# A change to a kernel

A Trainium2 kernel in raw Bass. Each change is traced through the code before it is run; then its result is given, and at the end why.

## The inputs

From the reference program:

~~~python
D_MODEL = 1024
BATCH = 1
SEQ = 256
DEPTH = 2
DEC_BATCH = 8
DEC_SEQ = 8
PAST_LEN = 256
PAGE_SIZE = 128
N_EVEN = (DEPTH + 1) // 2
N_ODD = DEPTH // 2
A_HEADS = 8
A_KV_HEADS = 2
A_HEAD_DIM = D_MODEL // 16
A_WIDTH = A_HEADS * A_HEAD_DIM
ROT_DIM = A_HEAD_DIM // 4
ROPE_THETA = 500000.0
IDX_HEADS = 4
IDX_DIM = A_HEAD_DIM
TOPK_MAX = 256
Q_BLOCK = 128
RET_HEADS = 4
RET_HEAD_DIM = D_MODEL // 8
RET_WIDTH = RET_HEADS * RET_HEAD_DIM
RET_THETA = 10000.0
RET_CHUNK = 128
D_RNN = D_MODEL
RG_BLOCKS = 8
RG_BLOCK_W = D_RNN // RG_BLOCKS
CONV_W = 4
RG_C = 8.0
D_FF = 128 * ((8 * D_MODEL // 3 + 127) // 128)
EPS = 1e-6
N_MOD = 9
EVEN_SIZES = (A_WIDTH, A_KV_HEADS * A_HEAD_DIM, A_KV_HEADS * A_HEAD_DIM, IDX_HEADS * IDX_DIM, IDX_HEADS, IDX_DIM,
              RET_WIDTH, RET_WIDTH, RET_WIDTH, RET_WIDTH)
P_EVEN = sum(EVEN_SIZES)
kernel_name = 'hybrid_dsa_retention_rglru_step'
~~~

The reference program's inputs, by name, type and shape:

~~~text
x_prompt: float32 [1, 256, 1024]
x_sample: float32 [8, 8, 1024]
cache_k: float32 [1, 20, 128, 2, 64]
cache_v: float32 [1, 20, 128, 2, 64]
cache_kidx: float32 [1, 20, 128, 64]
state_ret: float32 [1, 8, 4, 128, 128]
state_conv: float32 [1, 8, 3, 1024]
state_rglru: float32 [1, 8, 1024]
page_table: int32 [8, 2]
c_prompt: float32 [1, 1024]
c_sample: float32 [8, 1024]
w_ada: float32 [2, 1024, 9216]
b_ada: float32 [2, 9216]
g_pre: float32 [2, 3, 1024]
g_post: float32 [2, 3, 1024]
w_ffn_gate: float32 [2, 2, 1024, 2816]
w_ffn_up: float32 [2, 2, 1024, 2816]
w_ffn_down: float32 [2, 2, 2816, 1024]
w_in_even: float32 [1, 1024, 3140]
w_out_even: float32 [1, 1024, 1024]
w_in_odd: float32 [1, 1024, 2048]
w_out_odd: float32 [1, 1024, 1024]
conv_w: float32 [1, 4, 1024]
conv_b: float32 [1, 1024]
w_rg_a: float32 [1, 8, 128, 128]
b_rg_a: float32 [1, 1024]
w_rg_x: float32 [1, 8, 128, 128]
b_rg_x: float32 [1, 1024]
rg_lambda: float32 [1, 1024]
~~~

## The kernel

This version passes the check below. Parts that the changes do not touch are left out, as marked.

~~~python
from contextlib import ExitStack
import numpy as np
import concourse.bass as bass
from concourse import mybir
P = 128
F32 = mybir.dt.float32
F32R = mybir.dt.float32r
I32 = mybir.dt.int32
ALU = mybir.AluOpType
ACT = mybir.ActivationFunctionType
AX = mybir.AxisListType.X
D = 1024
KC = D // P
PTOK = 256
NB, NT = 8, 8
STOK = NB * NT
TOK = PTOK + STOK
NCOND = 1 + NB
# ... lines 19 to 23 left out
ADA_COLS = 256
# ... lines 25 to 32 left out
NH, NKV = 8, 2
NR = NH // NKV
NIH = 4
RH = 4
TOPK_P = 64
TOPK_S = 66
KEYS_S = PAST + STOK
# ... lines 40 to 58 left out
OUT_TILES = KC // 2
ODD_IN_TILES = KC
W_BASE = {}
_n = 0
for _stage, _count in (("gate0", FC), ("down0", 2 * KC), ("even_in", EVEN_IN_TILES),
                       ("even_out", OUT_TILES), ("gate1", FC), ("down1", 2 * KC),
                       ("gate2", FC), ("down2", 2 * KC), ("odd_in", ODD_IN_TILES),
                       ("odd_out", OUT_TILES), ("gate3", FC), ("down3", 2 * KC)):
    W_BASE[_stage] = _n
# ... lines 68 to 72 left out
def into(stage, others=0):
    return [(stage, "root", EXTRA), (stage, "spread", KC - EXTRA + others)]
ADA_PLAN += into("even_in")
# ... lines 76 to 79 left out
ADA_PLAN += into("gate1", 2)
ADA_PLAN += [("gate1", 9, 6)]
ADA_PLAN += into("gate2", 2)
ADA_PLAN += [("gate2", 9, 6)]
ADA_PLAN += into("odd_in", 2)
ADA_PLAN += [("odd_tail", 9, 6), ("odd_tail", 12, 3), ("odd_tail", 15, 5)]
ADA_PLAN += into("gate3")
# ... lines 87 to 94 left out
def at_pieces(stage, i):
    return ADA_PIECES.get((stage, i), ())
# ... lines 97 to 102 stand in the diff
    return ADA_TURNS.get((stage, i), ()) if isinstance(i, int) else ()
EXTRA_STAGES = ("even_in", "gate1", "gate2", "odd_in", "gate3")
EXTRA_AT = {p: (stage, q) for stage in EXTRA_STAGES for q, p in enumerate(ADA_PIECES[stage, "root"])}
A_RANK = {p: r for r, p in enumerate(p for p in range(KC * A_UNITS)
                                     if p not in EXTRA_AT and p not in set(pieces_of("attention")))}
A_HELD = {r: p for p, r in A_RANK.items()}
# ... lines 109 to 118 stand in the diff
NTC = len(TC)
WIDE = 64
class Steps:
    def __init__(self, eng, sem):
        self.eng, self.sem, self.n = eng, sem, 0
# ... lines 124 to 127 left out
    def wait(self, at=None):
# ... lines 129 to 141 left out
def build(nc, t):
    with ExitStack() as ctx:
        sems = {}
        def sem(name):
            if name not in sems:
                sems[name] = ctx.enter_context(nc.semaphore(name))
            return sems[name]
# ... lines 149 to 172 left out
        w_raw = sb("w_raw", [P, 2, 2048])
# ... lines 174 to 179 left out
        w_hi = [sb(f"w_hi{s}", [P, 2048], F32R) for s in range(2)]
        w_lo = [sb(f"w_lo{s}", [P, 2048], F32R) for s in range(2)]
# ... lines 182 to 214 left out
        ps = ctx.enter_context(nc.psum_tensor("ps", [P, 8, 512], F32))
        B_ADA, B_MOD, B_STAT = (4, 7), 5, 6
        def phase():
            stack = ExitStack()
            return stack, lambda name, shape, dt=F32: stack.enter_context(nc.sbuf_tensor(name, shape, dt))
# ... lines 220 to 225 stand in the diff
        mid_hi = pb("mid_hi", [P, FC, TOK], F32R)
        mid_lo = pb("mid_lo", [P, FC, TOK], F32R)
# ... lines 228 to 236 stand in the diff
        sqx = pb("sqx", [P, KC, TOK])
        front = pb("front", [P, FRONT_OWN, 8 * ADA_COLS])
        stack.close()
        stack, pb = phase()
# ... lines 241 to 247 left out
        sel_x = pb("sel_x", [P, 2, STOK])
        hmask = pb("hmask", [P, NIH])
# ... lines 250 to 261 left out
        qdec = pb("qdec", [P, RH, P + STOK])
        dec_p = pb("dec_p", [P, RH, P])
        dec_s = pb("dec_s", [STOK, RH, STOK])
        kdec = pb("kdec", [P, 2, RH])
# ... lines 266 to 269 left out
        stack, pb = phase()
# ... lines 271 to 275 left out
        out_hi = under.enter_context(nc.sbuf_tensor("out_hi", [P, KC, TOK], F32R))
        out_lo = under.enter_context(nc.sbuf_tensor("out_lo", [P, KC, TOK], F32R))
# ... lines 278 to 291 left out
        gtmp = f
        w_landed = [[sem(f"w_landed{s}{h}") for h in range(2)] for s in range(2)]
# ... lines 294 to 299 stand in the diff
        piece_landed = [sem(f"piece_landed{s}") for s in range(N_LENT)]
        a_used = sem("a_used")
# ... lines 302 to 308 left out
        mid_high = sem("mid_high")
        mid_ready = sem("mid_ready")
# ... lines 311 to 346 left out
        def halves(width):
            return slice(0, 1024), slice(1024, width)
# ... lines 349 to 379 left out
        even_in_dma, even_const = sem("even_in_dma"), sem("even_const")
# ... lines 381 to 424 left out
        def lent(q):
            if q >= LENT:
                return a_raw[:, A_SLOTS - 1, :] if q == LENT else lent_x[:, :]
            cols = slice(1024 * (q % 2), 1024 * (q % 2 + 1))
            return w_raw[:, q // 2, cols] if q < 4 else (lent_hi, lent_lo)[q // 2 - 2][:, cols]
# ... lines 430 to 432 left out
            first = 2 * c % A_SLOTS
            return a_raw[:, first:first + 2, :].rearrange("p a n -> p (a n)")
# ... lines 435 to 444 stand in the diff
            low_ahead(gp, stage, 0)
            for k in range(2, KC):
                samples(gp, stage, k)
        def extra_load(gp, stage):
            if stage == "gate1":
                gp.wait_ge(xn_ready, 8 * (PREP["even_out"] + 1))
                gp.wait_ge(kvo_stored, 16 * 3)
            else:
                gp.wait_ge(w_used, CR + XN_LAST[stage])
# ... lines 454 to 458 left out
        def small_loads(gp):
# ... lines 460 to 464 left out
            for dst, src in ((g_post[:, :, :], t["g_post"]), (pages[:, :], t["pages"]), (lam[:, :], t["lam"])):
                gp.dma_start(dst, src).then_inc(late_in, 16)
# ... lines 467 to 470 left out
        def extra_slot(stage, q):
            return (ex_out if stage == "gate1" else ex_xn)[:, q, :]
        XN_LAST = {"even_in": W_BASE["gate0"] + FC, "gate2": W_BASE["gate1"] + FC, "odd_in": W_BASE["gate2"] + FC,
                   "gate3": W_BASE["odd_in"] + ODD_IN_TILES}
# ... lines 475 to 486 left out
        def gp_even(gp):
            gp.wait_ge(xn_ready, 8 * (PREP["even_in"] + 1))
# ... lines 489 to 510 left out
        def even_constants(sp_):
            sp_.wait_ge(w_used, CR + W_BASE["even_in"])
# ... lines 513 to 521 stand in the diff
            gp.wait_ge(s2_ready, h + 1)
            gp.dma_start(t["ret_p"][h], s2[:, h, :]).then_inc(st_stored, 16)
            gp.wait_ge(st_ready, h + 1)
            gp.dma_start(t["ret_s"][:, h].rearrange("b d v -> d b v"), state_of(h)).then_inc(st_stored, 16)
        def pe_even(pe, three_passes, w_half, two_tiles, ada_pieces, ada_transpose):
            base = W_BASE["even_in"]
            def block_of(n, b, bank, slot_, h):
                w_half(n, h)
                pe.wait_ge(p_evac, PB + b - 3)
                for k in range(KC):
                    last = three_passes(ps[:, bank, 0:TOK], slot_, (h * KC + k) * P, xn_hi[:, k, :],
# ... lines 533 to 535 left out
                last.then_inc(half_used if h == 0 and b < EVEN_BLOCKS - 1 else w_used, 1)
# ... lines 537 to 559 left out
            def after(b):
# ... lines 561 to 565 left out
                elif b == 12:
                    pe.wait_ge(even_in_dma, 16 * EVEN_DMAS)
                    pe.wait_ge(even_const, 16 * EVEN_CONSTS)
# ... lines 569 to 590 left out
            two_tiles("even_in", True)
# ... lines 592 to 755 left out
        def act_even(act, steps, split_w, n_half, ada_copy):
            base = W_BASE["even_in"]
            def evacuate(t_, j, b, kinds):
                if t_:
                    split_w(base + t_ + 1, (base + j + 1) % 2, HALF_TILE if t_ + 2 == EVEN_IN_TILES else 2048)
                for h in range(len(kinds)):
                    if h == 0 and len(kinds) == 2:
                        act.wait_ge(half_used, t_ + 1)
                    else:
                        act.wait_ge(w_used, CR + base + t_ + 1)
# ... lines 766 to 771 left out
                    if b + h == B_KI:
                        for to in (0, HD):
                            act.activation(proj[to:to + HD, B_KI, :], ps[0:HD, 2 * j + h, 0:TOK], ACT.Copy)
                        act.activation(proj[0:32, B_WI, :], ps[HD:HD + 32, 2 * j + h, 0:TOK], ACT.Copy).then_inc(p_evac, 1)
# ... lines 776 to 781 left out
            for b in range(0, EVEN_BLOCKS, 2):
# ... lines 783 to 786 left out
                if b == 10:
# ... lines 788 to 793 left out
                    act.activation(vtok[0:STOK, 2, :], ps[0:STOK, 6, 2 * P:3 * P], ACT.Copy).then_inc(vw_ready, 1)
# ... lines 795 to 801 left out
            def spread(h):
# ... lines 803 to 807 left out
                act.activation(kt[0:STOK, 2, :], ps[0:STOK, 0, 2 * P:3 * P], ACT.Copy,
                               scale=kdec[0:STOK, 1, h:h + 1]).then_inc(kt_ready, 1)
# ... lines 810 to 828 left out
            act.wait_ge(even_const, 16 * EVEN_CONSTS)
            act.wait_ge(sp_e, 1)
            act.activation(sp[1][:, :], sp[0][:, :], ACT.Exp, scale=-1.0).then_inc(sp_x, 1)
            for h in range(RH):
# ... lines 833 to 837 left out
                act.activation(s1[:, :], ps[:, 2, 0:P], ACT.Copy).then_inc(s1_ready, 1)
                turned(2 * h)
                act.wait_ge(xs_done, h + 1)
                act.activation(xs[:, :, :], ps[:, 0:2, 0:P], ACT.Copy).then_inc(xs_ready, 1)
# ... lines 842 to 847 left out
                else:
                    act.wait_ge(rep_done, 1)
                    act.activation(bias_r[:, :, :], ps[:, 0:2, 0:KEYS_S], ACT.Copy).then_inc(rep_ready, 1)
# ... lines 851 to 862 left out
            for i, k in enumerate(EVEN_OUT_ORDER):
                act.wait_ge(o_ready, min(i, RH) + 1)
                act.activation(xn_hi[:, k, :], f[:, k, :], ACT.Copy).then_inc(xn_high, 1)
        def rectify(act, x_):
# ... lines 867 to 869 left out
            if x_ < 3:
                bank = (4, 6, 4)[x_]
                dst, src = relu[:, x_ % 2, :].rearrange("p (r n) -> p r n", r=2), ps[:, bank:bank + 2, 0:2 * P]
            else:
                dst, src = relu[:, x_ % 2, 0:KEYS_S], ps[:, x_ + 3, 0:KEYS_S]
            act.activation(dst, src, ACT.Relu, scale=HD ** -0.5).then_inc(relu_ready, 1)
        def dve_even(dve, steps, split_w, softplus_start, ada_bias):
            base = W_BASE["even_in"]
            def rotate_halves(b, par):
                dve.wait_ge(p_evac, PB + b + 1)
                src = proj[:, b, :]
# ... lines 881 to 884 left out
                dve.tensor_tensor(src, src, rope_b[:, par, :], ALU.add).then_inc(rope_done, 1)
            def rotate(b, par):
                dve.wait_ge(p_evac, PB + b + 1)
                src = proj[:, b, :]
# ... lines 889 to 893 left out
                dve.tensor_tensor(src, src, rope_b[:, par, :], ALU.add).then_inc(rope_done, 1)
# ... lines 895 to 921 left out
            for b in range(0, EVEN_BLOCKS, 2):
# ... lines 923 to 933 left out
                if b == 8:
# ... lines 935 to 947 left out
                    dve.wait_ge(even_const, 16 * EVEN_CONSTS)
# ... lines 949 to 1032 left out
            def leave(u):
# ... lines 1034 to 1038 left out
                for g in range(NKV):
                    rows = slice(HD * g, HD * (g + 1))
                    src = ps[rows, 7, :].rearrange("p (b g r t) -> p g b r t", b=NB, g=NKV, r=NR)
# ... lines 1042 to 1081 left out
            def low(i, k):
                dve.wait_ge(xn_high, 8 * PREP["even_out"] + i + 1)
                dve.tensor_tensor(xn_lo[:, k, :], f[:, k, :], xn_hi[:, k, :].bitcast(F32), ALU.subtract)\
                   .then_inc(xn_ready, 1)
# ... lines 1086 to 1110 left out
        def odd_constants(sp_):
            sp_.wait_ge(w_used, CR + W_BASE["odd_in"])
            sp_.wait_ge(moments_done, SUB["down2"] + 1)
            for dst, src in ((cst[:, :, :, :], t["conv_state"]), (cw[:, :, :], t["conv_w"]), (cb[:, :, :], t["conv_b"]),
                             (brg[:, :, :], t["b_rg"]), (h0[:, :, :], t["h0"]), (wrg[:, :, :], t["w_rg"])):
                sp_.dma_start(dst, src).then_inc(odd_in_dma, 16)
# ... lines 1117 to 1123 left out
        def pe_odd(pe, three_passes, w_half, two_tiles, ada_pieces, ada_transpose):
            base = W_BASE["odd_in"]
            def block_of(q):
# ... lines 1127 to 1132 left out
                last.then_inc(half_used if h == 0 else w_used, 1)
# ... lines 1134 to 1153 left out
        def act_odd(act, steps, split_w, n_half, ada_copy):
# ... lines 1155 to 1166 left out
            def multiplied(q):
# ... lines 1168 to 1170 left out
                else:
                    act.wait_ge(w_used, CR + base + c + 1)
# ... lines 1173 to 1242 left out
            def high(k):
                act.wait_ge(y_ready, k + 1)
                act.activation(out_hi[:, k, :], f[:, k, :], ACT.Copy).then_inc(xn_high, 1)
# ... lines 1246 to 1255 left out
        def dve_odd(dve, steps, split_w, ada_bias):
# ... lines 1257 to 1340 left out
            def low(k):
                dve.wait_ge(xn_high, 8 * PREP["odd_out"] + k + 1)
                dve.tensor_tensor(out_lo[:, k, :], f[:, k, :], out_hi[:, k, :].bitcast(F32), ALU.subtract)\
                   .then_inc(xn_ready, 1)
# ... lines 1345 to 1377 left out
        def _(sp_):
            def load_w(src, tile, n, width=2048, only=(0, 1)):
                s = slot(n)
                for h in only:
                    cols = halves(width)[h]
                    if not (isinstance(n, int) and n < 2):
                        sp_.wait_ge(w_split, CR + 2 * n + h - 3)
                    sp_.dma_start(w_raw[:, s, cols], row(src, tile)[:, cols]).then_inc(w_landed[s][h], 16)
            def load_front(c):
                sp_.dma_start(front_slot(c), row(t["front"], c)).then_inc(piece_landed[c], 16)
# ... lines 1388 to 1393 left out
            sp_.dma_start(cT[:, :, :], t["cT"]).then_inc(c_in, 16)
# ... lines 1395 to 1401 left out
            def gate_loads(ff):
# ... lines 1403 to 1409 left out
                gate_loops(sp_, ff, body)
            def down_loads(ff):
# ... lines 1412 to 1416 left out
                down_loops(sp_, ff, body)
            def proj_loads(stage, first_tile, tiles):
                for i in tiles:
                    half = stage == "even_in" and i == EVEN_IN_TILES - 1
                    load_w(t["pj"], first_tile + i, W_BASE[stage] + i, HALF_TILE if half else 2048)
            def lent_load(n):
                q = lent_of(n)
                sp_.dma_start(lent(q), row(t["ada"], lent_pieces[n] - 2 * KC)).then_inc(piece_landed[q], 16)
            def lent_loads():
                for n in range(2, len(lent_pieces)):
                    q = lent_of(n)
                    if n >= N_LENT:
                        sp_.wait_ge(a_used, lent_pieces[n - N_LENT] + 1)
                    elif q < 4:
                        sp_.wait_ge(w_split, CR + 2 * (W_BASE["even_out"] + q // 2))
                    elif q == 4:
                        sp_.wait_ge(w_used, CR + W_BASE["even_out"])
                    lent_load(n)
                sp_.wait_ge(a_used, lent_pieces[-1] + 1)
            lent_pieces = pieces_of("attention")
            gate_loads(0)
# ... lines 1438 to 1444 stand in the diff
            proj_loads("even_in", 0, range(8, EVEN_IN_TILES))
            proj_loads("even_out", EVEN_IN_TILES, range(1))
            lent_loads()
            proj_loads("even_out", EVEN_IN_TILES, range(1, OUT_TILES))
# ... lines 1449 to 1452 left out
            proj_loads("odd_in", EVEN_IN_TILES + OUT_TILES, range(2))
            odd_constants(sp_)
            proj_loads("odd_in", EVEN_IN_TILES + OUT_TILES, range(2, ODD_IN_TILES))
            proj_loads("odd_out", EVEN_IN_TILES + OUT_TILES + ODD_IN_TILES, range(OUT_TILES))
            gate_loads(3)
            down_loads(3)
            def store_y(k, done, count):
                sp_.wait_ge(done, count)
                sp_.dma_start(t["y"][k], x[:, k, :]).then_inc(out_done, 16)
# ... lines 1462 to 1467 left out
            store_y(6, x_ready, 8 * 5 + 3)
            store_y(7, x_ready, 8 * 5 + 4)
# ... lines 1470 to 1480 stand in the diff
                w_half(W_BASE[stage], 0)
                w_half(W_BASE[stage], 1)
                for i, k in enumerate(EVEN_OUT_ORDER if stage == "even_out" else range(KC)):
# ... lines 1484 to 1486 left out
                    for b in range(2):
                        last = three_passes(ps[:, banks[b], 0:TOK], s, (b * KC + k) * P, xn_hi[:, k, :],
# ... lines 1489 to 1491 left out
                return last
# ... lines 1493 to 1508 stand in the diff
                        last.then_inc(w_used, 1)
            def ada_pieces(stage, i, part=slice(None)):
                for p in at_pieces(stage, i)[part]:
                    u, k = divmod(p, KC)
                    if stage == "attention":
# ... lines 1514 to 1517 left out
                        out, cols = 4, slice(0, ADA_COLS)
                    elif p in EXTRA_AT:
# ... lines 1520 to 1526 left out
                    if stage != "attention":
                        if k == 0 and u >= 2:
                            pe.wait_ge(row_ready, u - 1)
                        out, cols = B_ADA[u % 2], slice(0, ADA_COLS)
                    for g in range(4):
                        last = pe.matmul(ps[32 * g:32 * (g + 1), out, cols], c32[:, k, :],
# ... lines 1533 to 1554 left out
            def front_stage():
                n = W_BASE["gate0"]
                def tile(y_, k):
# ... lines 1558 to 1564 left out
                    if k == KC - 1:
                        last.then_inc(w_used, 1)
# ... lines 1567 to 1627 left out
            def stat_last(stage):
                def old(k):
                    pe.matmul(ps[:, PE_ADDS[k], 0:TOK], ident[:, :], x[:, k, :], start=True, stop=False)
                def grown(k):
                    pe.wait_ge(y_grown, k + 1 + k % 2)
                    pe.matmul(ps[:, PE_ADDS[k], 0:TOK], ident[:, :], f[:, k, :], start=False, stop=True).then_inc(y_sum, 1)
# ... lines 1634 to 1673 left out
            def gate_up(ff):
                stage = f"gate{ff}"
                def body(i, first=False):
# ... lines 1677 to 1683 left out
                    for j in range(2):
# ... lines 1685 to 1693 left out
                        last.then_inc(w_used, 1)
                        ada_transpose(stage, 2 * i + j)
                gate_loops(pe, ff, body)
            def down(ff):
                stage = f"down{ff}"
                pe.wait_ge(mid_ready, FC * (ff + 1) - 1)
                def body(i, end=False):
                    for m in range(2):
# ... lines 1702 to 1705 left out
                        for h in range(2):
# ... lines 1707 to 1718 left out
                            last.then_inc(w_used, 1)
# ... lines 1720 to 1722 left out
            def out_projection(stage):
                first, hi, lo = 2, xn_hi, xn_lo
                pe.wait_ge(y_evac, CR + 8 * SUB[stage])
                if stage == "odd_out":
                    first, hi, lo = 4, out_hi, out_lo
                    two_tiles(stage, True)
                    ada_transpose(stage, 0)
                else:
                    both_blocks(stage, W_BASE[stage] % 2, OUT_BANKS[stage][0:2]).then_inc(w_used, 1)
                for q in range(first, KC):
# ... lines 1733 to 1736 left out
                    for k in range(KC):
                        last = three_passes(ps[:, OUT_BANKS[stage][q], 0:TOK], n % 2, (h * KC + k) * P, hi[:, k, :],
                                            lo[:, k, :], k == 0, k == KC - 1)
                    last.then_inc(half_used if h == 0 else w_used, 1)
            pe.sem_inc(w_used, CR)
# ... lines 1742 to 1746 left out
            stats("down0", "even_in")
            pe_even(pe, three_passes, w_half, two_tiles, ada_pieces, ada_transpose)
            out_projection("even_out")
            stats("even_out", "gate1")
            gate_up(1)
            down(1)
            stats("down1", "gate2")
# ... lines 1754 to 1756 left out
            pe_odd(pe, three_passes, w_half, two_tiles, ada_pieces, ada_transpose)
            out_projection("odd_out")
            stats("odd_out", "gate3")
            gate_up(3)
            down(3)
            stat_last("down3")
        @block.scalar
# ... lines 1764 to 1776 stand in the diff
            def ada_copy(*units):
                for u in units:
                    act.wait_ge(a_used, KC * (u + 1))
                    if u >= A_ROWS:
# ... lines 1781 to 1788 stand in the diff
            def root_front():
                act.wait_ge(stat_done, 1)
                act.activation(rms3[:, :], ps[0:TN, B_YSUM, 0:WIDE * NTC:WIDE], ACT.Sqrt, bias=eps[0:TN, 0:1]).then_inc(rms_ready, 1)
            def root_x(prep):
                act.wait_ge(mean_ready, PNORM[prep])
                act.activation(rms3[:, :], mean_x[:, :], ACT.Sqrt, bias=eps[0:TN, 0:1]).then_inc(rms_ready, 1)
# ... lines 1795 to 1803 stand in the diff
                    act.activation(sqx[:, k, :], x[:, k, :], ACT.Square).then_inc(sqx_ready, 1)
            def modulated(sub, k):
# ... lines 1806 to 1811 left out
                act.activation(xn_hi[:, k, :], f[:, k, :], ACT.Copy).then_inc(xn_high, 1)
            def modulate(prep):
                sub = PNORM[prep]
# ... lines 1815 to 1817 left out
            def front_stage():
                def copied(c):
# ... lines 1820 to 1822 left out
                    act.activation(ada_row[:, c % A_ROWS, :], ps[:, B_ADA[c % 2], 0:ADA_COLS], ACT.Copy)\
# ... lines 1824 to 1828 left out
                split_w(0, 0, only=(0,))
                chunk(0)
                split_w(0, 0, only=(1,))
# ... lines 1832 to 1834 left out
                split_w(1, 1)
# ... lines 1836 to 1841 left out
            def gate_up(ff):
                stage = f"gate{ff}"
                def body(i, first=False):
                    for j in range(2):
                        n, p = W_BASE[stage] + 2 * i + j, FC * ff + 2 * i + j
# ... lines 1847 to 1854 stand in the diff
                        if not (first and j == 0):
                            ada_copy(*turns(stage, 2 * i + j))
                        act.wait_ge(w_used, CR + n + 1)
                        act.wait_ge(gu_free, CR + p - 1)
                        act.activation(sil[:, j, :], ps[:, 2 * j, 0:TOK], ACT.Silu).then_inc(sil_ready, 1)
                        if first and j == 0:
                            split_w(n + 2, n % 2, only=(1,))
                        act.wait_ge(gu_free, CR + p + 1)
                        act.activation(at(mid_hi, 2 * i + j), hbuf[:, j, :], ACT.Copy).then_inc(mid_high, 1)
                gate_loops(act, ff, body)
            def leave(stage, q, b, m):
# ... lines 1866 to 1869 left out
                act.activation(at(f, m)[:, 0:PTOK], ps[:, bank, 0:PTOK], ACT.Copy,
# ... lines 1871 to 1879 left out
            def down(ff):
                stage = f"down{ff}"
                act.wait_ge(coef_ready, 2 * SUB[stage] + 2)
                def body(i, last=False):
                    for m in range(2):
                        for h in range(2):
                            j = 2 * m + h
                            if not (last and ff == N_FFN - 1 and j == 3):
                                n_half[0] = (W_BASE[stage] + j + 1) // 2 + 2 * i
                                split_w(W_BASE[stage] + 4 * i + j + 1, (W_BASE[stage] + j + 1) % 2,
                                        2048 if last and j == 3 else HFC * P)
                            if h == 0 and ff < N_FFN - 1 and 2 * i + m:
                                square_f(stage, 2 * i + m - 1)
# ... lines 1893 to 1898 stand in the diff
            def out_projection(stage, done):
                for i in range(OUT_TILES):
                    n, q = W_BASE[stage] + i, 8 * SUB[stage] + 2 * i
                    if i == 1 and stage == "odd_out":
                        split_w(n + 1, (n + 1) % 2, only=(1,))
                    elif i or stage == "even_out":
                        split_w(n + 1, (n + 1) % 2)
# ... lines 1906 to 1911 left out
                    act.wait_ge(half_used, done + i + 1)
                    leave(stage, q, 0, 2 * i)
# ... lines 1914 to 1919 stand in the diff
            steps = Steps(act, act_step)
            for s_, v in ((mid_high, CR), (p_evac, PB), (row_ready, 2)):
# ... lines 1922 to 1932 left out
            roots("down0", "even_in")
            modulate("even_in")
            act_even(act, steps, split_w, n_half, ada_copy)
            out_projection("even_out", EVEN_IN_TILES)
            roots("even_out", "gate1")
            modulate("gate1")
            gate_up(1)
            down(1)
            roots("down1", "gate2")
            modulate("gate2")
# ... lines 1943 to 1946 left out
            act_odd(act, steps, split_w, n_half, ada_copy)
            out_projection("odd_out", EVEN_IN_TILES + OUT_TILES + ODD_IN_TILES)
            roots("odd_out", "gate3")
            modulate("gate3")
# ... lines 1951 to 1954 left out
            for i, (k, bank) in enumerate(PE_ADDS.items()):
                act.wait_ge(y_sum, i + 1)
                act.activation(x[:, k, :], ps[:, bank, 0:TOK], ACT.Copy).then_inc(y_added, 1)
        @block.vector
        def _(dve):
            def split_w(n, s, width=2048, only=(0, 1)):
                for h in only:
                    cols = halves(width)[h]
                    dve.wait_ge(w_high, 2 * n + h + 1)
                    dve.tensor_tensor(w_lo[s][:, cols], w_raw[:, s, cols], w_hi[s][:, cols].bitcast(F32),
                                      ALU.subtract).then_inc(w_split, 1)
            def ada_bias(stage, i):
                units = turns(stage, i)
                if units:
                    dve.wait_ge(sel_done, units[-1] + 1)
                for y_, u in enumerate(units):
                    dst, bias = modT[:, KC * u:KC * (u + 1), :], b_ada[:, KC * u:KC * (u + 1)]
                    if stage == "attention":
                        src = ps[:, B_MOD, 8 * y_ * NCOND:8 * (y_ + 1) * NCOND].rearrange("p (c g n) -> p c g n", c=2, g=4)
                    else:
                        src = ps[:, B_MOD, 2 * P * y_:2 * P * (y_ + 1)].rearrange("p (c g n) -> p c g n", c=2, g=4)
                        src = src[:, :, :, 0:NCOND]
                    dve.tensor_tensor(dst.rearrange("p (g c) n -> p c g n", g=4),
                                      src,
# ... lines 1979 to 1993 left out
            def mod_units(sub, which):
# ... lines 1995 to 2000 stand in the diff
            def mean_square(stage, prep):
# ... lines 2002 to 2020 left out
            def normed(prep, stage=None):
                j, sub = PREP[prep], PNORM[prep]
                def low(k):
                    dve.wait_ge(xn_high, 8 * j + k + 1)
                    dve.tensor_tensor(xn_lo[:, k, :], f[:, k, :], xn_hi[:, k, :].bitcast(F32), ALU.subtract)\
                       .then_inc(xn_ready, 1)
                def scaled(k):
                    dve.wait_ge(x_ready, 8 * (sub - 1) + k + 1)
                    dve.tensor_tensor(f[:, k, :], x[:, k, :], ps[:, B_RX, 0:TOK], ALU.mult).then_inc(xr_ready, 1)
# ... lines 2030 to 2039 left out
                def late_chunks():
                    residual(2)
                    scaled(2)
                    low(1)
# ... lines 2044 to 2065 stand in the diff
                def grown(*ks):
                    for k in ks:
                        grow(k)
                dve.wait_ge(r_ready, y_stat(stage))
                grown(0, 1, 2)
                mean_square(stage, prep)
                grown(3)
                invert(x_stat(prep), rx3)
                grown(4)
                residual(0, 1)
                dve.wait_ge(r_ready, x_stat(prep))
                scaled(0)
                sample_scale(0)
                sample_shift(0)
                scaled(1)
                sample_scale(1)
                sample_shift(1)
                low(0)
                late_chunks()
            def gate_up(ff):
                stage = f"gate{ff}"
                def body(i, first=False):
                    for j in range(2):
                        n, p = W_BASE[stage] + 2 * i + j, FC * ff + 2 * i + j
                        if first and j == 0:
                            split_w(n + 2, n % 2, only=(0,))
                        elif not first:
                            split_w(n + 1, (W_BASE[stage] + j + 1) % 2)
# ... lines 2094 to 2100 left out
                        dve.tensor_tensor(at(mid_lo, 2 * i + j), hbuf[:, j, :],
                                          at(mid_hi, 2 * i + j).bitcast(F32), ALU.subtract).then_inc(mid_ready, 1)
# ... lines 2103 to 2149 left out
            def down(ff):
# ... lines 2151 to 2154 left out
                def body(i, last=False):
                    for m in range(2):
                        for h in range(2):
                            j = 2 * m + h
                            if not (last and ff == N_FFN - 1 and j == 3):
                                split_w(W_BASE[stage] + 4 * i + j + 1, (W_BASE[stage] + j + 1) % 2,
                                        2048 if last and j == 3 else HFC * P)
                            if h == 0 and ff < N_FFN - 1 and 2 * i + m:
# ... lines 2163 to 2168 stand in the diff
                        else:
                            leave(stage, 8 * SUB[stage] + 2 * i + m, m, 2 * i + m)
                        ada_bias(stage, 2 * i + m)
                down_loops(dve, ff, body)
            def out_projection(stage, done):
                gate_factors(SUB[stage])
                for i in range(OUT_TILES):
                    n = W_BASE[stage] + i
                    if i == 1 and stage == "odd_out":
                        split_w(n + 1, (n + 1) % 2, only=(1,))
                    elif i or stage == "even_out":
                        split_w(n + 1, (n + 1) % 2, only=(0,) if i == OUT_TILES - 1 else (0, 1))
# ... lines 2181 to 2184 left out
                    if i == 0 and stage == "odd_out":
                        split_w(n + 2, n % 2, only=(0,))
                    if i == 1:
# ... lines 2188 to 2193 stand in the diff
            def sum_squares():
                added = {}
                for k in range(2, KC):
# ... lines 2197 to 2200 left out
                    both = dve.tensor_tensor(sqx[:, r, :], sqx[:, r, :], sqx[:, k, :], ALU.add)
                    if k < KC - 2:
                        added[k] = steps.did(both)
                    else:
                        both.then_inc(sqx_added, 1)
            def front_stage():
                def scaled(k):
                    dve.tensor_tensor(f[:, k, :], x[:, k, :], ps[:, B_RY, 0:TOK], ALU.mult).then_inc(xr_ready, 1)
# ... lines 2209 to 2223 left out
                def low(k):
                    dve.wait_ge(xn_high, k + 1)
                    dve.tensor_tensor(xn_lo[:, k, :], f[:, k, :], xn_hi[:, k, :].bitcast(F32), ALU.subtract)\
                       .then_inc(xn_ready, 1)
# ... lines 2228 to 2322 left out
            def add_out(k, grown):
                dve.wait_ge(y_grown, grown)
# ... lines 2325 to 2402 left out
def lay_out(a):
# ... lines 2404 to 2423 left out
    cols = []
# ... lines 2425 to 2438 left out
    cols = r(D, D) + r(0, D)
# ... lines 2440 to 2483 left out
~~~

## The check

Each version is built for the chip and then run in the instruction-level simulator with its race detector on. The run must end, and the outputs must be finite and agree with the reference within bounds. A version can fail by a data race, a semaphore race, a deadlock, NaN or inf, wrong values, a read of memory that it has not written, or a refusal by the build. The simulator fills memory that was never written with NaN and refuses most reads of bytes that still belong to an earlier tile.

## Change 1, to the kernel above

~~~diff
--- before.py
+++ after.py
@@ -97,6 +97,18 @@
 ADA_TURNS = {("gate0", 8): [2], ("gate0", 16): [3], ("down0", 2): [4],
              ("attention", 0): [5, 6, 7, 8, 9], ("gate1", 0): [10], ("gate1", 13): [11], ("gate2", 0): [12],
              ("gate2", 13): [13], ("odd_tail", 0): [14], ("odd_out", 0): [15, 16], ("gate3", 0): [17]}
+HALF_AHEAD = {"even_in": 1, "gate1": 2, "gate2": 3, "gate3": 4}
+BY_TWO = [(0, 0), (1, 0), (0, 1), (1, 1)]
+for _k in range(2, KC):
+    BY_TWO += [(0, _k), (1, _k), (2, _k - 2), (3, _k - 2)]
+BY_TWO += [(2, 6), (3, 6), (2, 7), (3, 7)]
+BY_THREE = [(q, k) for k in range(5) for q in range(3)]
+for _k in range(5, KC):
+    BY_THREE += [(3, _k - 5)] + [(q, _k) for q in range(3)]
+BY_THREE += [(3, k) for k in range(3, KC)]
+OUT_ORDER = [(q, k) for k in range(3) for q in range(2)]
+OUT_ORDER += [(q, k - 3 * (q // 2)) for k in range(3, KC) for q in range(4)]
+OUT_ORDER += [(q, k) for k in range(5, KC) for q in (2, 3)]
 A_ROWS = 6
 FRONT_OWN = 5
 def turns(stage, i):
@@ -109,10 +121,6 @@
 EVEN_OUT_ORDER = [4, 5, 6, 7, 0, 1, 2, 3]
 PE_ADDS = {0: 3, 1: 4, 3: 7, 5: 5}
 PARTNER = list(range(8, 16)) + list(range(8)) + list(range(16, 32))
-RAMP_ORDER = [(q, k) for k in range(5) for q in range(3)] + [(3, 0)] + [(q, 5) for q in range(3)]
-RAMP_ORDER += [(3, k) for k in range(1, 5)] + [(q, k) for k in (6, 7) for q in range(3)] + [(3, k) for k in (5, 6, 7)]
-OUT_RAMP = [(q, k) for k in range(3) for q in range(2)]
-OUT_RAMP += [(q, k - 3 * (q // 2)) for k in range(3, KC) for q in range(4)] + [(q, k) for k in range(5, KC) for q in (2, 3)]
 CR = 2
 TN = 107
 TC = (0, TN, TOK - TN)
@@ -220,6 +228,8 @@
         def moment_buffers(name, pb):
             return {"xf_sum": pb("xf_sum_" + name, [P, TOK])[:, :], "ff_sum": pb("ff_sum_" + name, [P, TOK])[:, :],
                     "xf": pb("xf_" + name, [P, TOK])[:, :], "ff": pb("ff_" + name, [P, 2, TOK])[:, :, :]}
+        def half_of_tile(prep):
+            return half_out if prep in ("gate1", "gate3") else half_down
         def sums_of(stage):
             return sums_down if stage.startswith("down") else sums_out
         stack, pb = phase()
@@ -228,9 +238,11 @@
         sil = pb("sil", [P, 2, TOK])
         hbuf = pb("hbuf", [P, 2, TOK])
         sums_down = moment_buffers("d", pb)
+        half_down = [pb("half_hi_d", [P, 1024], F32R), pb("half_lo_d", [P, 1024], F32R)]
         stack.close()
         stack, pb = phase()
         sums_out = moment_buffers("o", pb)
+        half_out = [pb("half_hi_o", [P, 1024], F32R), pb("half_lo_o", [P, 1024], F32R)]
         ex_out = pb("ex_out", [P, EXTRA, 4 * ADA_COLS])
         stack.close()
         stack, pb = phase()
@@ -294,6 +306,7 @@
         w_high = sem("w_high")
         w_split = sem("w_split")
         w_used = sem("w_used")
+        half_high, half_split = sem("half_high"), sem("half_split")
         fr_row, fr_sel, fr_mod = sem("fr_row"), sem("fr_sel"), sem("fr_mod")
         a_landed = [sem(f"a_landed{s}") for s in range(A_SLOTS)]
         ex_landed = [sem(f"ex_landed{q}") for q in range(EXTRA)]
@@ -435,10 +448,13 @@
         def low_ahead(gp, stage, h):
             n = W_BASE[stage] + 1
             cols = halves(2048)[h]
-            gp.wait_ge(w_high, 2 * n + h + 1)
-            gp.wait_ge(w_split, CR + 2 * n + h)
+            both = 2 if stage in HALF_AHEAD else 1
+            gp.wait_ge(w_high, 2 * n + both)
+            gp.wait_ge(w_split, CR + 2 * n)
+            if stage in HALF_AHEAD:
+                gp.wait_ge(half_split, HALF_AHEAD[stage])
             gp.tensor_tensor(w_lo[n % 2][:, cols], w_raw[:, n % 2, cols], w_hi[n % 2][:, cols].bitcast(F32),
-                             ALU.subtract).then_inc(w_split, 1)
+                             ALU.subtract).then_inc(w_split, both)
         def boundary(gp, stage, loaded=0):
             ada_load(gp, ADA_PIECES[stage, "spread"][loaded:])
             extra_load(gp, stage)
@@ -513,9 +529,11 @@
             sp_.wait_ge(moments_done, SUB["down0"] + 1)
             for dst, src in ((bias_p[:, :, :], t["bias_p"]), (bias_s[:, :], t["bias_s"]),
                              (rep_s[:, :, :], t["rep_s"]), (sel_s[:, :, :], t["sel_s"]),
-                             (sel_x[:, :, :], t["sel_x"]),
-                             (hmask[:, :], t["hmask"]), (dec_p[:, :, :], t["dec_p"]),
-                             (qdec[:, :, :], t["qdec"]), (kdec[:, :, :], t["kdec"]),
+                             (sel_x[:, :, :], t["sel_x"]), (hmask[:, :], t["hmask"])):
+                sp_.dma_start(dst, src).then_inc(even_const, 16)
+        def decay_constants(sp_):
+            sp_.wait_ge(w_used, CR + W_BASE["even_in"] + 2)
+            for dst, src in ((dec_p[:, :, :], t["dec_p"]), (qdec[:, :, :], t["qdec"]), (kdec[:, :, :], t["kdec"]),
                              (bmask[:, :], t["bmask"]), (dec_s[:, :, :], t["dec_s"])):
                 sp_.dma_start(dst, src).then_inc(even_const, 16)
         def store_states(gp, h):
@@ -1438,7 +1456,9 @@
             down_loads(0)
             proj_loads("even_in", 0, range(2))
             even_constants(sp_)
-            proj_loads("even_in", 0, range(2, 8))
+            proj_loads("even_in", 0, range(2, 6))
+            decay_constants(sp_)
+            proj_loads("even_in", 0, range(6, 8))
             sp_.wait_ge(a_used, lent_pieces[0])
             for n in range(2):
                 lent_load(n)
@@ -1470,11 +1490,12 @@
             sp_.wait_ge(out_done, 16 * KC)
         @block.tensor
         def _(pe):
-            def three_passes(out, s, w_at, xhi, xlo, start, stop):
-                hi = w_hi[s][:, w_at:w_at + P]
+            def three_passes(out, s, w_at, xhi, xlo, start, stop, ahead=None):
+                parts = ahead or (w_hi[s], w_lo[s])
+                hi = parts[0][:, w_at:w_at + P]
                 pe.matmul(out, hi, xhi, start=start, stop=False)
                 pe.matmul(out, hi, xlo, start=False, stop=False)
-                return pe.matmul(out, w_lo[s][:, w_at:w_at + P], xhi, start=False, stop=stop)
+                return pe.matmul(out, parts[1][:, w_at:w_at + P], xhi, start=False, stop=stop)
             def w_half(n, h):
                 pe.wait_ge(w_split, CR + 2 * n + h + 1)
             def both_blocks(stage, s, banks):
@@ -1493,16 +1514,20 @@
             def two_tiles(stage, signal_half=False):
                 n = W_BASE[stage]
                 hi, lo = (out_hi, out_lo) if stage == "odd_out" else (xn_hi, xn_lo)
-                for q, k in (OUT_RAMP if stage == "odd_out" else RAMP_ORDER):
+                order = OUT_ORDER if stage == "odd_out" else BY_THREE if stage in HALF_AHEAD else BY_TWO
+                for q, k in order:
                     y_, b = divmod(q, 2)
+                    ahead = q == 3 and stage in HALF_AHEAD
                     if k == 0 and b == 0 and stage == "odd_out":
                         pe.wait_ge(o_evac, 2 * KC - 2 + 2 * y_)
                     if q == 0:
                         pe.wait_ge(xn_ready, 8 * PREP[stage] + k + 1)
-                    if k == 0:
+                    if k == 0 and ahead:
+                        pe.wait_ge(half_split, HALF_AHEAD[stage])
+                    elif k == 0:
                         w_half(n + y_, b)
-                    last = three_passes(ps[:, q, 0:TOK], (n + y_) % 2, (b * KC + k) * P, hi[:, k, :],
-                                        lo[:, k, :], k == 0, k == KC - 1)
+                    last = three_passes(ps[:, q, 0:TOK], (n + y_) % 2, (b * KC * (not ahead) + k) * P, hi[:, k, :],
+                                        lo[:, k, :], k == 0, k == KC - 1, half_of_tile(stage) if ahead else None)
                     if k == KC - 1 and b == 0 and signal_half:
                         last.then_inc(half_used, 1)
                     elif k == KC - 1 and b == 1:
@@ -1764,13 +1789,13 @@
         def _(act):
             def sqrt_table():
                 act.activation(warm[:, :], eps[:, :], ACT.Sqrt)
-            def split_w(n, s, width=2048, only=(0, 1), used=True):
+            def split_w(n, s, width=2048, only=(0, 1), used=True, count=1):
                 if used:
                     act.wait_ge(w_used, CR + n - 1)
                 for h in only:
                     cols = halves(width)[h]
                     act.wait_ge(w_landed[s][h], 16 * (half_of(n) + 1))
-                    act.activation(w_hi[s][:, cols], w_raw[:, s, cols], ACT.Copy).then_inc(w_high, 1)
+                    act.activation(w_hi[s][:, cols], w_raw[:, s, cols], ACT.Copy).then_inc(w_high, count)
             def half_of(n):
                 return n // 2 if isinstance(n, int) else n_half[0]
             n_half = [0]
@@ -1781,8 +1806,12 @@
                         act.wait_ge(sel_done, u - A_ROWS + 1)
                     src = ps[:, 4, 0:ADA_COLS] if 6 <= u < 10 else ps[:, B_ADA[u % 2], 0:ADA_COLS]
                     act.activation(ada_row[:, u % A_ROWS, :], src, ACT.Copy).then_inc(row_ready, 1)
-            def ahead(stage, only=(0, 1)):
-                split_w(W_BASE[stage] + 1, (W_BASE[stage] + 1) % 2, only=only)
+            def ahead(stage, only=(0, 1), count=1):
+                split_w(W_BASE[stage] + 1, (W_BASE[stage] + 1) % 2, only=only, count=count)
+            def half_ahead(prep):
+                n = W_BASE[prep] + 1
+                act.wait_ge(w_landed[n % 2][1], 16 * (n // 2 + 1))
+                act.activation(half_of_tile(prep)[0][:, :], w_raw[:, n % 2, halves(2048)[1]], ACT.Copy).then_inc(half_high, 1)
             def root_y(stage):
                 act.wait_ge(stat_done, SUB[stage] + 2)
                 act.activation(rms3[:, :], ps[0:TN, B_YSUM, 0:WIDE * NTC:WIDE], ACT.Sqrt, bias=eps[0:TN, 0:1]).then_inc(rms_ready, 1)
@@ -1795,9 +1824,10 @@
             def roots(stage, prep):
                 root_y(stage)
                 square_f(stage, KC - 1)
-                ahead(prep, (0,))
+                ahead(prep, (0,), 2 if prep in HALF_AHEAD else 1)
                 root_x(prep)
-                ahead(prep, (1,))
+                if prep not in HALF_AHEAD:
+                    ahead(prep, (1,))
             def squares_x(prep):
                 for k in range(KC):
                     act.wait_ge(x_in[2 * k // KC], 16)
@@ -1847,8 +1877,8 @@
                         if first and j == 0:
                             if ff:
                                 act.activation(warm[:, :], eps[:, :], ACT.Silu)
+                            ada_copy(*turns(stage, 0))
                             split_w(n + 2, n % 2, only=(0,))
-                            ada_copy(*turns(stage, 0))
                         elif not first:
                             n_half[0] = (W_BASE[stage] + j + 1) // 2 + i
                             split_w(n + 1, (W_BASE[stage] + j + 1) % 2)
@@ -1893,6 +1923,8 @@
                         ada_copy(*turns(stage, 2 * i + m))
                         if last and m == 1:
                             sqrt_table()
+                            if ff < 2:
+                                half_ahead(("even_in", "gate2")[ff])
                         act.wait_ge(w_used, CR + W_BASE[stage] + 4 * i + 2 * m + 2)
                         leave(stage, 8 * SUB[stage] + 2 * i + m, m, 2 * i + m)
                 down_loops(act, ff, body)
@@ -1914,6 +1946,8 @@
                     if i == 0 and stage == "odd_out":
                         split_w(n + 2, n % 2, only=(0,))
                     square_f(stage, 2 * i)
+                    if i == OUT_TILES - 1:
+                        half_ahead("gate1" if stage == "even_out" else "gate3")
                     act.wait_ge(w_used, CR + n + 1)
                     leave(stage, q + 1, 1, 2 * i + 1)
             load_x(act, 1)
@@ -1995,6 +2029,11 @@
                 return NMOD * (sub // 3) + 3 * (sub % 3) + which + 1
             def ahead(stage, only=(0, 1)):
                 split_w(W_BASE[stage] + 1, (W_BASE[stage] + 1) % 2, only=only)
+            def half_low(prep):
+                hi, lo = half_of_tile(prep)
+                dve.wait_ge(half_high, HALF_AHEAD[prep])
+                dve.tensor_tensor(lo[:, :], w_raw[:, (W_BASE[prep] + 1) % 2, halves(2048)[1]], hi[:, :].bitcast(F32),
+                                  ALU.subtract).then_inc(half_split, 1)
             def invert(s, r3):
                 dve.wait_ge(rms_ready, s)
                 dve.reciprocal(r3[:, :], rms3[:, :]).then_inc(rstd_ready, 1)
@@ -2044,22 +2083,20 @@
                     residual(3)
                     scaled(3)
                     low(2)
+                    if prep in HALF_AHEAD:
+                        dve.wait_ge(w_split, CR + 2 * W_BASE[prep] + 4)
+                    else:
+                        dve.wait_ge(w_split, CR + 2 * W_BASE[prep] + 3)
+                        ahead(prep, (1,))
                     residual(4)
                     scaled(4)
                     low(3)
-                    grown(5)
-                    residual(5)
-                    scaled(5)
-                    low(4)
-                    dve.wait_ge(w_split, CR + 2 * W_BASE[prep] + 3)
-                    ahead(prep, (1,))
-                    low(5)
-                    for k in (6, 7):
+                    for k in range(5, KC):
                         grown(k)
                         residual(k)
                         scaled(k)
-                    low(6)
-                    low(7)
+                        low(k - 1)
+                    low(KC - 1)
                 def residual(*ks):
                     for k in ks:
                         add(k)
@@ -2163,6 +2200,8 @@
                                 add_ff(stage, 2 * i + m - 1)
                         if ff < N_FFN - 1 and last and m == 0:
                             scale_factors(ff + 1 + (ff > 0))
+                        if ff < 2 and last and m == 1:
+                            half_low(("even_in", "gate2")[ff])
                         dve.wait_ge(w_used, CR + W_BASE[stage] + 4 * i + 2 * m + 2)
                         if ff < N_FFN - 1:
                             leave_with_moments(stage, m, 2 * i + m)
@@ -2188,6 +2227,8 @@
                         ada_bias(stage, 0)
                     elif i == 2:
                         scale_factors(2 if stage == "even_out" else 5)
+                    if i == OUT_TILES - 1:
+                        half_low("gate1" if stage == "even_out" else "gate3")
                     dve.wait_ge(w_used, CR + n + 1)
                     add_ff(stage, 2 * i)
                     leave_with_moments(stage, 1, 2 * i + 1)
~~~

### Trace

1. The hunks, in order.
   - Tables: `HALF_AHEAD`, `BY_TWO`, `BY_THREE` and `OUT_ORDER` replace `RAMP_ORDER` and `OUT_RAMP`.
   - Buffers: `half_down` joins the down phase. `half_out` goes before `ex_out` in the out phase. Each is a pair of [P, 1024] F32R, 8192 bytes per partition.
   - Semaphores: `half_high` and `half_split`.
   - Pool engine: `low_ahead` waits `half_split` and adds `both` to `w_split`.
   - Constants: five decay DMAs move to `decay_constants`, behind `w_used` CR + base + 2.
   - SP: `even_in` loads are split 2-6, decay, 6-8.
   - PE: `three_passes` takes `ahead`; `two_tiles` takes the new orders and reads the half buffers for q = 3.
   - ACT: `split_w` takes `count`; `half_ahead` is new; `roots` drops the second half; `ada_copy` moves before `split_w(n + 2)`.
   - DVE: `half_low` is new and `late_chunks` is reordered.

2. Do the orders cover every pair once? `BY_THREE`: k = 0..4 with q = 0,1,2; then k = 5,6,7 each with (3, k-5) first, so q = 3 gets 0,1,2; then (3, 3..7). Four times eight, 32 pairs. `BY_TWO`: q = 0,1 get k = 0..7, q = 2,3 get 0..5, then 6 and 7. `OUT_ORDER` expands to the same list as `OUT_RAMP`. Within each q, k ascends, so `start` is first and `stop` last. Each q has its own bank, so a start does not clear another group's bits. In both new orders (1,7) precedes (3,7), and (0,k) precedes (1,k), so the signals keep tile order and the `xn_ready` waits hold.

3. `w_high` and `w_split` by number, with n = W_BASE + 1. Tile n-1 ends at `w_split` CR + 2n. In a `HALF_AHEAD` stage ACT runs `ahead(prep, (0,), 2)`, so `w_high` goes from 2n to 2n + 2. Pool waits `w_high` 2n + 2, `w_split` CR + 2n and `half_split`, then adds 2, giving CR + 2n + 2. DVE waits `CR + 2 * W_BASE[prep] + 4`, the same number. Its next split wait, 2(n+1) + 1, is met by ACT's next half. PE's `w_half(n, 0)` needs CR + 2n + 1, which only Pool's jump passes. The counts agree. In `odd_in`, `both` is 1, DVE waits CR + 2n + 1 and adds the last one.

4. Can SP overwrite `w_raw` while the half is being read? Load n + 2 half 0 needs CR + 2(n+2) - 3 = CR + 2n + 1, half 1 needs CR + 2n + 2. Both come from Pool's increment. Pool waited for `half_split`, which follows DVE's read of `w_raw`; that followed `half_high`, after ACT's read. ACT's read of half 0 is behind `w_high`. The chain closes both readers.

5. Does `half_ahead` wait for a tile that cannot land? After down0 or down1, SP needs `w_split` CR + 2n - 2 for tile n half 1, meaning tile n-2 split. DVE does that at j = 2 in the last body, before `half_low`. In `even_out`, tile n-2 is out tile 3, split in trip i = 2, and `half_ahead` stands in i = 3. The landing count 16 * (n // 2 + 1) is the one `split_w` uses for a static tile. DVE waits `half_high` 1, 2, 3, 4 for even_in, gate1, gate2, gate3, the program order of the four calls. No cycle shows.

6. Does the earlier DVE wait in `late_chunks` deadlock? It now follows `low(2)`, which waits for ACT's `xn_high` of chunk 2. Pool issues `low_ahead(gp, stage, 0)` before `samples(gp, stage, k)` from k = 2. Pool needs ACT's first half, which comes in `roots` before `modulate`, plus `half_split`, signalled in the preceding down or out stage. Nothing Pool needs there comes from a later DVE chunk in the printed lines.

7. PE's q = 3 reads. `ahead` is true, the first k = 0 waits `half_split` at the stage's number, and the column offset drops the `KC` part: `(b * KC * (not ahead) + k) * P` gives 0..896 of 1024. The lo operand is written by DVE before `half_split`, the hi operand by ACT before `half_high`. Both are F32R in SBUF, like `w_hi`. Values match the old split of columns 1024..2047.

8. Aliasing of `half_down`. Down phase bytes: `mid_hi` 28160, `mid_lo` to 56320, `sil` to 58880, `hbuf` to 61440, sums to 67840, half to 76032. For gate2 the following phase is the same one, with no overlap. For `even_in`, even buffers overlay it. The decay tables, allocated late in the even phase, are DMA'd only after `w_used` CR + base + 2, once both first tiles are read. The offsets of the other even buffers are left out.

9. Does the split starve an `even_const` waiter? Six plus five DMAs make the former eleven. `decay_constants` waits only for tiles base and base + 1, loaded earlier; loads 2..5 precede it and 6..7 follow. The waiters of `16 * EVEN_CONSTS` come after block 8. No hang.

10. Aliasing of `half_out`, bytes 6400 to 14592. In gate1 and gate3 `mid_hi` chunk 5 starts at 6400. ACT writes chunk 1 only after tile 1's `w_used`, the end of PE's reads of the half, and chunk 5 later still. `ex_out` moves up 8192 bytes; its DMAs stay behind `xn_ready` and `kvo_stored`. At `even_out` i = 3 ACT writes `half_out`. PE has read all of `xn` at least once by then, which retires attention's compute reads. Whether a store's source lies in those bytes, and whether `out_hi` placed through `under` does in `odd_out`, is left out. The printed lines show no conflict, but this is the least covered place.

11. `ada_copy` before `split_w(n + 2, only=(0,))` in the first gate trip. For unit 10 it needs `a_used` 88, and the gate1 boundary pieces total eight before later pieces. It copies bank 4 while tiles use banks 0 to 3. PE needs neither to finish tile 1, so no cycle forms.

12. Weighing. Counts, landings, both halves' readers and the PE waits close. The riskiest new access is ACT's write of `half_out` during the out projections, over bytes that belonged to even or odd buffers. What orders it in print is the `w_used` chain behind `xn_ready`. Should it fail, a data race would be met first. The forecast is that the version passes, with that layout as the remaining doubt.

Verdict before the run: it passes the check (chance of passing: 70 in 100).

### Result

The version passed the check. It also gave the right result on a Trainium2 chip.

## Why change 1 passed

A near version failed with a data race:

~~~text
RaceCondition: Single-core race (core 0)
WRITE(mid_lo) without proper synchronization with prior op READ(half_lo_o) which is PE instruction #3226, but this WRITE is only synchronized with PE instructions through #3220.
Prior Instruction I-4579 :  PE Matmult out=[dt.float32@ps_set+1536:[[4096, 128], [1, 320]]] in=[dt.float32r@xn_hi_set+960:[[2560, 128], [1, 320]], dt.float32r@half_lo_o_set+384:[[1024, 128], [1, 128]]] start_tensor_calc=False stop_tensor_calc=False tile_size=(128, 128) tile_position=(0, 0) 
[cut]
~~~

From that version to this one:

~~~diff
--- before.py
+++ after.py
@@ -243,6 +243,6 @@
         stack, pb = phase()
         sums_out = moment_buffers("o", pb)
+        half_out = [pb("half_hi_o", [P, 1024], F32R), pb("half_lo_o", [P, 1024], F32R)]
         ex_out = pb("ex_out", [P, EXTRA, 4 * ADA_COLS])
-        half_out = [pb("half_hi_o", [P, 1024], F32R), pb("half_lo_o", [P, 1024], F32R)]
         stack.close()
         stack, pb = phase()
~~~

The easiest place to break is the first gate tile after an output projection. There PE still reads `half_out` for q = 3, while ACT and DVE already write `mid_hi` and `mid_lo`, which overlay it.

Of PE's tile signals, ACT's Silu for tile 0 waits only for `w_used` CR + n + 1, given at (1,7) of `BY_THREE`. Chunk 0 of both mid buffers may follow at once. Chunk 1 needs tile 1's `w_used`, given at (3,7), after the last read of the half.

Now `half_out` stands directly after `sums_out`, in bytes 6400 to 14592. That is `mid_hi` chunks 5 to 11, all written after (3,7). Chunk 0 of `mid_hi` ends at 1280, and `mid_lo` starts at 28160.

The near version put `half_out` behind `ex_out`. The value of `EXTRA` is left out. With 4 (likely), `half_lo_o` would lie at 26880 to 30976, over `mid_lo` chunk 0 at 28160 to 29440.

The message fits. After (1,7) come (2,7) and (3,3), six matmuls. If #3220 is the last of (1,7), #3226 is the third pass of (3,3). Its output at `ps` + 1536 is bank 3, and `half_lo_o` + 384 is k = 3.

The overlay and the wait come from the code, the unordered pair from the message.

The trace in hindsight. The forecast was right. Step 10 decided it: bytes 6400 to 14592, `mid_hi` chunk 5 at 6400, and the `w_used` of tile 1 before chunk 1. It did not say that chunk 0 is the one chunk free to overlap q = 3, and step 12 ranked the write of `half_out` in the projections higher.

Step 11 is false in "the gate1 boundary pieces total eight": `into("gate1", 2)` gives EXTRA + (KC - EXTRA + 2) = 10.

Step 9 is not supported in "come after block 8": DVE's wait is printed below `if b == 8:` at the depth of its body, with lines left out between, so it may stand inside it. `decay_constants` comes after the load of tile 5, which needs only tile 3 split, so it still closes.

Steps 8 and 10 left even and odd buffer offsets open, in left-out lines. The pass shows no conflict there in the simulator, and the chip run gave the right result.

To carry over. When a buffer is overlaid on a later stage's outputs and PE reads it in a ramp over two tiles, find which output chunk may be written after the first tile's signal alone, and check in bytes that the buffer misses that chunk in each overlaid tensor.
